# A change to a kernel

A Trainium2 kernel in raw Bass. Each change is traced through the code before it is run; then its result is given, and at the end why.

## The inputs

From the reference program:

~~~python
D_MODEL = 1024
BATCH = 1
SEQ = 128
DEPTH = 2
DEC_BATCH = 1
DEC_SEQ = 256
PAST_LEN = 128
GRID_W = 64
GDN_HEADS = 4
GDN_DK = 128
GDN_DV = 128
GDN_W = GDN_HEADS * GDN_DV
SHORT_CONV = 5
GDN_CHUNK = 64
GLA_HEADS = 4
GLA_DK = 64
GLA_DV = 128
GLA_KW = GLA_HEADS * GLA_DK
GLA_VW = GLA_HEADS * GLA_DV
GLA_RANK = 16
GLA_TAU = 16.0
GLA_CHUNK = 64
DIFF_HEADS = 4
DIFF_DH = 64
DIFF_VD = 2 * DIFF_DH
DIFF_QW = DIFF_HEADS * 2 * DIFF_DH
DIFF_VW = DIFF_HEADS * DIFF_VD
Q_BLOCK = 128
ROPE_THETA = 10000.0
MIX_W = 512
N_BRANCH = 3
N_EXPERTS = 16
N_GROUPS = 4
GROUP_SIZE = N_EXPERTS // N_GROUPS
TOP_K = 2
D_FF = 512
ALPHA = (2 * DEPTH) ** 0.25
BETA_INIT = (8 * DEPTH) ** -0.25
EPS = 1e-6
IN_SIZES = (3 * GDN_W, GDN_W, 2 * GDN_HEADS, 2 * GDN_HEADS,
            GLA_KW, GLA_KW, GLA_VW, GLA_VW, 2 * GLA_RANK,
            DIFF_QW, DIFF_QW, DIFF_VW, N_BRANCH * D_MODEL)
IN_SPLITS = tuple(sum(IN_SIZES[:i + 1]) for i in range(len(IN_SIZES) - 1))
D_IN = sum(IN_SIZES)
~~~

The reference program's inputs, by name, type and shape:

~~~text
x_prompt: float32 [1, 128, 1024]
x_sample: float32 [1, 256, 1024]
c: float32 [1, 1024]
state_gdn: float32 [1, 2, 2, 4, 128, 128]
state_gla: float32 [1, 2, 2, 4, 64, 128]
cache_k: float32 [1, 2, 128, 4, 128]
cache_v: float32 [1, 2, 128, 4, 128]
c_ctx: float32 [1024]
w_mod: float32 [2, 1024, 6144]
b_mod: float32 [2, 6144]
w_in: float32 [2, 1024, 8240]
gdn_conv: float32 [2, 5, 1536]
gdn_a_log: float32 [2, 2, 4]
gdn_dt_bias: float32 [2, 2, 4]
gdn_norm: float32 [2, 128]
gla_w_gate: float32 [2, 2, 16, 256]
gla_b_gate: float32 [2, 2, 256]
gla_norm: float32 [2, 128]
diff_lambda: float32 [2, 4, 64]
diff_norm: float32 [2, 128]
w_branch: float32 [2, 3, 512, 1024]
w_out: float32 [2, 1024, 1024]
ln_g: float32 [2, 2, 1024]
ln_b: float32 [2, 2, 1024]
router_w: float32 [1024, 16]
router_b: float32 [16]
exp_w_gate: float32 [2, 16, 1024, 512]
exp_w_up: float32 [2, 16, 1024, 512]
exp_w_down: float32 [2, 16, 512, 1024]
~~~

## The kernel

This version passes the check below. Parts that the changes do not touch are left out, as marked.

~~~python
from contextlib import ExitStack
import concourse.bass as bass
import numpy as np
from concourse import mybir
F32 = mybir.dt.float32
U32 = mybir.dt.uint32
ALU = mybir.AluOpType
ACT = mybir.ActivationFunctionType
AX = mybir.AxisListType
P = 128
D = 1024
KC = D // P
DEPTH = 2
SEQ, DEC = 128, 256
T = (SEQ + DEC) // P
TOK = T * P
H = 4
W5 = 512
GLA_DK = 64
HALF = 64
# ... lines 21 to 25 left out
E = 16
NG = 4
ALPHA = (2 * DEPTH) ** 0.25
EPS = 1e-6
TAU = 16.0
DIR = 2
LEVELS = 7
CW = TOK + 2
# ... lines 34 to 40 stand in the diff
    return 0.8 - 0.6 * float(np.exp(-0.3 * l))
def constants():
    k, i = np.arange(P)[:, None], np.arange(P)[None, :]
    same = (k // HALF) == (i // HALF)
    mats = dict(ident=k == i, tri0=k <= i, tri1=k >= i, ones=np.ones((P, P)))
# ... lines 46 to 49 left out
    base = i // HALF * HALF
    for d in range(DIR):
        upto = lambda t: same & ((k <= t) if d == 0 else (k >= t))
        ref = base + (HALF // 2 if d == 0 else HALF // 2 - 1)
        mats[f"sum{d}"] = upto(i)
# ... lines 55 to 60 stand in the diff
    cols["sel"] = sel
    e, f = np.arange(4)[:, None], np.arange(4)[None, :]
    cols["before"] = np.broadcast_to((f < e).astype(np.float32).reshape(1, 16), (P, 16))
    pos = np.arange(DEC)
    inv = np.float32(10000.0) ** (-np.arange(0, 32, 2, dtype=np.float32) / np.float32(32))
    rot = np.zeros((DEC, 2, 2, 2, 16), np.float32)
    for half, where in enumerate((pos // 64, pos % 64)):
# ... lines 68 to 71 left out
    at, where = 0, {}
# ... lines 73 to 75 left out
    return np.ascontiguousarray(np.concatenate(list(cols.values()), axis=1), np.float32), where
# ... lines 77 to 88 left out
def program(nc, a, consts, y_prompt, y_sample, new_gdn, new_gla, new_k, new_v):
    order = weight_stream()
    place = {key: n for n, key in enumerate(order)}
    _, cwhere = constants()
    with ExitStack() as ctx:
        def sb(name, width, parts=P):
            return ctx.enter_context(nc.sbuf_tensor(name, [parts, width], F32))
        sems = {}
        def sem(name):
            if name not in sems:
                sems[name] = ctx.enter_context(nc.semaphore(name))
            return sems[name]
        cst = sb("cst", sum(w for _, w in cwhere.values()))
        x = sb("x", T * D)
        xt = sb("xt", KC * TOK)
# ... lines 104 to 110 stand in the diff
        rbias = sb("rbias", E)
        wsmall = sb("wsmall", DEPTH * KC * 48)
        convrow = sb("convrow", DEPTH * P, 12 * TAPS)
        convc = sb("convc", 12 * TAPS)
# ... lines 115 to 125 stand in the diff
        tail = shared[:, 10752:13312]
        lnp, mtmp = tail[:, 0:2 * D], tail[:, 2 * D:]
        mrow = late[:, T * D:T * D + 2 * W5]
        ckv = tail[:, 0:2 * W5]
        u_gdn = shared[:, 6144:13312]
        u_gla = shared[:, 0:6144]
        u_att = proj
        banks = [ctx.enter_context(nc.psum_tensor(f"bank{b}", [P, W5], F32)) for b in range(8)]
        bank_full = [sem(f"bank{b}_full") for b in range(8)]
        bank_free = [sem(f"bank{b}_free") for b in range(8)]
        slot_in = [sem(f"slot{s}_in") for s in range(RING)]
        def c(name, a0=None, a1=None):
            at, w = cwhere[name]
            return cst[:, at + (a0 or 0):at + (w if a1 is None else a1)]
        def fan(ap, n):
            return ap.unsqueeze(1).broadcast_to([ap.shape[0], n, ap.shape[-1]])
        def wide(ap, w):
            return ap.unsqueeze(2).broadcast_to([ap.shape[0], ap.shape[1], w])
        xv = x[:, :].rearrange("p (t d) -> p t d", t=T)
        xtv = xt[:, :].rearrange("p (k t) -> p k t", k=KC)
# ... lines 146 to 154 left out
        yacc = proj[:, T * D:].rearrange("p (t d) -> p t d", t=T)
        ktok = late[:, 0:T * W5].rearrange("p (t w) -> p t w", t=T)
        vtok = late[:, T * W5:2 * T * W5].rearrange("p (t w) -> p t w", t=T)
        dqv = late[:, 0:T * W5].rearrange("p (t w) -> p t w", t=T)
        dkv = late[:, T * W5:2 * T * W5].rearrange("p (t w) -> p t w", t=T)
        dvv = late[:, 2 * T * W5:].rearrange("p (t w) -> p t w", t=T)
        mg = late[:, 0:T * D].rearrange("p (t d) -> p t d", t=T)
        ov = otok[:, :].rearrange("p (t w) -> p t w", t=T)
        ring_in = [ring[:, s * CHUNK_W:(s + 1) * CHUNK_W].rearrange("p (k n) -> p k n", k=KC) for s in range(RING)]
# ... lines 164 to 175 stand in the diff
        chunk_end = {}
        def take(pe, key):
            b = turn[0] % 8
            turn[0] += 1
# ... lines 180 to 199 stand in the diff
            at = (d * len(GD) + GD[name]) * W5
            return u_gdn[:, at:at + W5] if h is None else u_gdn[:, at + h * P:at + (h + 1) * P]
        def square(m):
# ... lines 203 to 226 left out
        def dp(s):
            return u_att[:, 3584 + s * KEYS:3584 + (s + 1) * KEYS]
        def dw(i):
# ... lines 230 to 235 stand in the diff
            act.wait_ge(sem("conv_done"), l * 12 + m + 1)
            act.activation(qk[:, m, 0:CW], conv_out(m), ACT.Silu).then_inc(sem("silu_done"), 1)
        def gate_in(act, name, l, v):
# ... lines 239 to 244 stand in the diff
        def branch_ot(act, l, br):
            for h in range(H):
                ps, free = full(act, ("ot", l, br, h))
                act.activation(ot[:, br * 4 + h, :], ps[:, 0:TOK], ACT.Copy).then_inc(free, 1)
        block = ctx.enter_context(nc.Block())
        def batch(l, p, d):
# ... lines 251 to 256 stand in the diff
            pe.transpose(ps[:, 0:16], crow[0:16, :], c("ident")[0:16, 0:16]).then_inc(ready, 1)
            drained(pe, "cond")
            scv = scol[:, :].rearrange("p (c k) -> p k c", c=2)
            def tokens_product(key, l, w_of, width=W5, scale_key=None):
                for t in range(T):
                    ps, ready = take(pe, (key, l, t))
# ... lines 263 to 266 left out
            def transpose_x(l, which):
# ... lines 268 to 278 left out
                drained(pe, ("xt", l, which, KC - 1))
# ... lines 280 to 286 left out
            def modulation(l, first):
                for j in range(first, first + 7):
                    if j < first + 6:
                        ps, ready = take(pe, ("mod", l, j))
                        slot = arrived(pe, ("mod", l, j))
# ... lines 292 to 312 left out
            for l in range(DEPTH):
# ... lines 314 to 318 left out
                for m in range(12):
                    ps, ready = take(pe, ("qkv", l, m))
                    slot = arrived(pe, ("qkv", l, m // 4))
# ... lines 322 to 337 left out
                for name in ("z",):
                    slot = arrived(pe, (name, l, 0))
# ... lines 340 to 516 left out
                for name in ("dq", "dk", "dv"):
                    slot = arrived(pe, (name, l, 0))
# ... lines 519 to 567 left out
                for s in range(3):
                    for half in range(2):
                        slot = arrived(pe, ("merge", l, 2 * s + half))
                        tokens_product(("mergel", 2 * s + half), l, lambda k: ring_in[slot][:, k, :])
                        chunk_end["merge", l, 2 * s + half] = (("mergel", 2 * s + half), l, T - 1)
                    slot = arrived(pe, ("branch", l, s))
# ... lines 574 to 583 left out
                for k in range(KC):
                    ps, ready = take(pe, ("mixt", l, k))
                    if k == 0:
                        drained(pe, ("branch", l, 2, T - 1, 1))
                        pe.wait_ge(sem("mixed"), l + 1)
# ... lines 589 to 591 left out
                drained(pe, ("mixt", l, KC - 1))
                for half in range(2):
                    slot = arrived(pe, ("out", l, half))
# ... lines 595 to 598 left out
                ps, ready = take(pe, ("router", l))
                pe.wait_ge(sem("router_in"), 32)
                for t in range(T):
                    for k in range(KC):
# ... lines 603 to 642 stand in the diff
            sp.dma_start(cst[:, :], consts).then_inc(sem("consts_in"), 16)
            sp.dma_start(crow[0:8, :], a["c_ctx"].rearrange("(k p) -> k p", p=P)).then_inc(sem("cond_in"), 16)
            sp.dma_start(crow[8:16, :], a["c"].rearrange("b (k p) -> (b k) p", p=P)).then_inc(sem("cond_in"), 16)
            sp.dma_start(xv[:, 0, :], a["x_prompt"][0]).then_inc(sem("x_in"), 16)
            sp.dma_start(xv[:, 1:3, :], a["x_sample"][0].rearrange("(t p) d -> p t d", p=P)).then_inc(sem("x_in"), 16)
            rows = lambda w: w.rearrange("(k p) n -> p k n", p=P)
            source = {
# ... lines 650 to 660 left out
            def load(key, e=None):
                name, l, j = key
                slot = place[key] % RING
                dst = (ring_dn if name in ("branch", "down") else ring_in)[slot]
                sp.dma_start(dst, source[name](l, j if e is None else e)).then_inc(slot_in[slot], 16)
            def reusable(key):
                n = place[key] - RING
                if n < 0:
# ... lines 669 to 676 stand in the diff
                for key in order[place["mod", l, 0]:place["gate", l, 0]]:
                    if key[0] == "mod":
                        j = key[2]
                        if l or j > 1:
                            drained(sp, ("mod", l, j - 2) if j > 1 else ("mod", l - 1, 10 + j))
                        sp.dma_start(brow[0:2, j % 2 * W5:(j % 2 + 1) * W5],
                                     a["b_mod"][l, j * W5:(j + 1) * W5].partition_broadcast(2))\
                            .then_inc(sem(f"bias_row{j % 2}_in"), 16)
                    reusable(key)
                    load(key)
# ... lines 687 to 696 stand in the diff
            def link(ins):
                steps[0] += 1
                ins.then_inc(sem("pool_steps"), 1)
                pool.wait_ge(sem("pool_steps"), steps[0])
            for l in range(DEPTH):
                pin = sem(f"params{l}_in")
# ... lines 703 to 724 left out
            link(pool.memset(s_gla[:, :], 0.0))
            pool.wait_ge(sem("gate_w_in"), 64)
            link(pool.memset(small[:, 1000:1001], 0.0))
            pool.memset(small[:, 1001:1002], 0.0).then_inc(sem("fixed_set"), 1)
            for l in range(DEPTH):
                if l:
                    pool.wait_ge(sem("mixed"), l)
                for at in (0, 130, 388):
                    ins = pool.memset(qk[:, :, at:at + 2], 0.0)
                    if at == 388:
                        ins.then_inc(sem("pads"), 1)
                def ln_params(which):
                    if which:
# ... lines 738 to 740 left out
                    for i, name in enumerate(("ln_g", "ln_b")):
                        pool.dma_start(lnp[:, i * D:(i + 1) * D], a[name][l, which].partition_broadcast(P)).then_inc(sem("ln_in"), 16)
# ... lines 743 to 765 left out
                for p, tiles in enumerate(PAIRS):
                    for d, t in enumerate(tiles):
# ... lines 768 to 778 left out
                        pool.tensor_tensor(gd(d, "m").rearrange("p (h i) -> p h i", h=H), fan(c("ident"), H),
                                           wide(col(BETA + t * 8 + d * 4, 4), P), ALU.mult).then_inc(sem("gdn_rows"), 1)
# ... lines 781 to 796 left out
                for d in range(DIR):
                    for hh in range(2):
                        if l:
                            full(pool, ("gla_inter", l - 1, 2, d, 1))
                        rows_ = slice(hh * 64, hh * 64 + 64)
# ... lines 802 to 811 left out
                for d in range(DIR):
                    drained(pool, ("gla_ds", l, 0, d, 1))
                    for hh in range(2):
                        rows_ = slice(hh * 64, hh * 64 + 64)
# ... lines 816 to 834 left out
        def _(act):
            steps = [0]
            def link(ins):
                steps[0] += 1
                ins.then_inc(sem("act_steps"), 1)
                act.wait_ge(sem("act_steps"), steps[0])
# ... lines 841 to 853 left out
            for l in range(DEPTH):
# ... lines 855 to 859 left out
                            act.wait_ge(sem("mixed"), l)
# ... lines 861 to 923 left out
                for p in range(3):
# ... lines 925 to 939 left out
                    for hh in range(2):
                        ins = act.activation(gl_qz[hh * 64:hh * 64 + 64, hh * W5:(hh + 1) * W5], ps[hh * 64:hh * 64 + 64, :], ACT.Copy)
# ... lines 942 to 953 left out
                act.activation(col(LAM, 2), col(LAM, 2), ACT.Exp).then_inc(sem("lam_exp"), 1)
                for t in range(T + 1):
                    ps, free = full(act, ("kt", l, t))
                    act.activation(dk_all[:, :, t * P:(t + 1) * P], ps[:, :].rearrange("p (h i) -> p h i", h=H), ACT.Copy).then_inc(free, 1)
                for t in range(T):
# ... lines 959 to 963 left out
                    for s in range(2):
                        ins = act.activation(u_att[s * 64:s * 64 + 64, s * W5:(s + 1) * W5], ps[s * 64:s * 64 + 64, :], ACT.Copy)
                    ins.then_inc(free, 1)
                    nk = P if t == 0 else KEYS
                    for hh in range(H + 1):
                        if hh < H:
                            n = (l * T + t) * H + hh
                            for s in range(2):
                                ps, free = full(act, ("sc", l, t, hh, s))
                                act.wait_ge(sem("neg_max"), 2 * n + s + 1)
                                act.activation(dp(s)[:, 0:nk], ps[:, 0:nk], ACT.Exp, bias=col(NM + s, 1), scale=DH ** -0.5,
                                               accum_out=col(SUMP + s, 1)).then_inc(free, 1)
                        if hh:
# ... lines 977 to 981 left out
                            act.activation(dwt(n % 2)[:, 0:nk], ps[:, 0:nk], ACT.Copy).then_inc(free, 1)
                branch_root(act, l, 2)
                branch_ot(act, l, 2)
                for s in range(3):
                    for half in range(2):
                        for t in range(T):
# ... lines 988 to 992 left out
                            act.activation(mg[:, t, half * W5:(half + 1) * W5], ps[:, :], ACT.Sigmoid).then_inc(free, 1)
                for k in range(KC):
                    ps, free = full(act, ("mixt", l, k))
                    act.activation(xtv[:, k, :], ps[:, 0:TOK], ACT.Copy).then_inc(free, 1)
                root(RS, T, "ln", l * 2 + 1)
# ... lines 998 to 1007 stand in the diff
            steps = [0]
            def link(ins):
                steps[0] += 1
                ins.then_inc(sem("dve_steps"), 1)
                dve.wait_ge(sem("dve_steps"), steps[0])
            def layer_norm(l, which):
                n = l * 2 + which
                for t in range(T):
                    for half in range(2):
                        ins = dve.bn_stats(col(ST + half * 6, 6), xv[:, t, half * W5:(half + 1) * W5])
                        link(ins)
                    link(dve.bn_aggr(col(MV + 2 * t, 2), col(ST, 12)))
                    ins = dve.tensor_scalar(col(RS + t, 1), col(MV + 2 * t + 1, 1), EPS, None, ALU.add)
                    if t < T - 1:
                        link(ins)
                ins.then_inc(sem("ln_var"), 1)
# ... lines 1024 to 1030 left out
                for t in range(T):
                    dve.tensor_tensor(xv[:, t, :], xv[:, t, :], lnp[:, D:2 * D], ALU.add).then_inc(sem("x_ready"), 1)
            def modulate(l, which):
                shift, scale = (0, 8) if which == 0 else (24, 32)
                for k in range(KC):
# ... lines 1036 to 1038 left out
                    dve.tensor_scalar(xtv[:, k, SEQ:], ps[:, SEQ:TOK], modv[:, scale + k, 1:2], modv[:, shift + k, 1:2],
                                      ALU.mult, ALU.add).then_inc(free, 1)
            def finish(l, br):
# ... lines 1042 to 1045 left out
                dve.tensor_scalar(col(SS, 12), col(SS, 12), 1.0 / P, EPS, ALU.mult, ALU.add).then_inc(sem("branch_var"), 1)
# ... lines 1047 to 1056 left out
            def mod_out(l, i):
# ... lines 1058 to 1060 left out
                dst = modt[:, i * 8:(i + 1) * 8]
# ... lines 1062 to 1078 left out
            for l in range(DEPTH):
# ... lines 1080 to 1085 left out
                for m in range(12):
# ... lines 1087 to 1091 left out
                    for k in range(1, TAPS):
                        ins = dve.scalar_tensor_tensor(out=tmp, in0=qk[:, m, k:k + CW], scalar=convc[:, 12 * k + m:12 * k + m + 1],
# ... lines 1094 to 1107 left out
                for m in range(8):
                    if m < 4:
                        ins = dve.scalar_tensor_tensor(out=qk[:, m, 0:CW], in0=qk[:, m, 0:CW], scalar=P ** -0.5, in1=qnorm(m),
                                                       op0=ALU.mult, op1=ALU.mult)
                    else:
                        ins = dve.tensor_tensor(qk[:, m, 0:CW], qk[:, m, 0:CW], qnorm(m), ALU.mult)
# ... lines 1114 to 1219 left out
                for p, tiles in enumerate(PAIRS):
# ... lines 1221 to 1241 left out
                    for step in range(2):
                        for d, t in enumerate(tiles):
# ... lines 1244 to 1254 left out
                            for hp in range(2):
                                for hh in range(2):
                                    rr, cc = slice(hh * 64, hh * 64 + 64), slice(hp * 256 + hh * P, hp * 256 + hh * P + P)
                                    g0 = (d * 2 + hp) * 2 + ch
                                    ins = dve.scalar_tensor_tensor(out=s[rr, cc], in0=s[rr, cc], scalar=gla_gt(p)[rr, g0:g0 + 1],
# ... lines 1260 to 1317 left out
                for s in range(3):
                    for t in range(T):
                        for half in range(2):
# ... lines 1321 to 1323 left out
                            if s == 0:
                                dve.tensor_tensor(mix[:, t, cut], mg[:, t, cut], ps[:, :], ALU.mult).then_inc(free, 1)
                                drained(dve, ("branch", l, s, t, half))
                            else:
                                dve.tensor_tensor(tmp, mg[:, t, cut], ps[:, :], ALU.mult).then_inc(free, 1)
                                drained(dve, ("branch", l, s, t, half))
                                ins = dve.tensor_tensor(mix[:, t, cut], mix[:, t, cut], tmp, ALU.add)
                                if s == 2 and t == T - 1 and half == 1:
                                    ins.then_inc(sem("mixed"), 1)
                                else:
                                    link(ins)
                for half in range(2):
                    for t in range(T):
# ... lines 1337 to 1339 left out
                        drained(dve, (("outl", half), l, t))
# ... lines 1341 to 1345 left out
                sc, bi, cm, eq, rk, gs, gr = (RTR + at for at in (0, 48, 96, 288, 480, 528, 540))
# ... lines 1347 to 1359 left out
                    link(dve.tensor_tensor(b3, b3, fan(c("before"), n), ALU.mult))
# ... lines 1361 to 1364 left out
                link(dve.tensor_tensor(col(bi, 48), col(bi, 48), col(rk, 48), ALU.mult))
                link(dve.tensor_reduce(col(gs, 12), col(bi, 48).rearrange("p (g f) -> p g f", f=4), AX.X, ALU.add))
                ranks(gs, T, gr)
                link(dve.tensor_scalar(col(gr, 12), col(gr, 12), 0.5, None, ALU.is_lt))
                link(dve.tensor_tensor(col(sc, 48), col(sc, 48), col(rk, 48), ALU.mult))
                link(dve.tensor_tensor(col(sc, 48).rearrange("p (g f) -> p g f", f=4), col(sc, 48).rearrange("p (g f) -> p g f", f=4),
# ... lines 1371 to 1396 stand in the diff
_INS = ["x_prompt", "x_sample", "c", "state_gdn", "state_gla", "cache_k", "cache_v", "c_ctx", "w_mod", "b_mod", "w_in",
        "gdn_conv", "gdn_a_log", "gdn_dt_bias", "gdn_norm", "gla_w_gate", "gla_b_gate", "gla_norm", "diff_lambda",
        "diff_norm", "w_branch", "w_out", "ln_g", "ln_b", "router_w", "router_b", "exp_w_gate", "exp_w_up", "exp_w_down"]
_OUTS = [("y_prompt", (1, SEQ, D)), ("y_sample", (1, DEC, D)), ("new_gdn", (1, DEPTH, 2, H, P, P)),
# ... lines 1401 to 1414 left out
~~~

## The check

Each version is built for the chip and then run in the instruction-level simulator with its race detector on. The run must end, and the outputs must be finite and agree with the reference within bounds. A version can fail by a data race, a semaphore race, a deadlock, NaN or inf, wrong values, a read of memory that it has not written, or a refusal by the build. The simulator fills memory that was never written with NaN and refuses most reads of bytes that still belong to an earlier tile.

## Change 1, to the kernel above

~~~diff
--- before.py
+++ after.py
@@ -34,7 +34,10 @@
 COL = (0, SEQ + 2, SEQ + 2 + P)
 IN_COL = dict(qkv=0, z=1536, ba=2048, gqk=2064, gv=2576, r=3088, lr=3600, dq=3632, dk=4144, dv=4656, merge=5168)
 RING = 3
-LOOP_BANKS = 7
+SLOTS = 64
+MORE = TOK * 2 // SLOTS
+LOOP_BANKS = 6
+EP = E + 2
 CHUNK_W = KC * W5
 PAIRS = ((0, 0), (1, 2), (2, 1))
 def lam_init(l):
@@ -55,6 +58,8 @@
         mats[f"rel{d}"] = upto(i).astype(float) - upto(ref).astype(float)
         mats[f"tail{d}"] = same.astype(float) - upto(i).astype(float)
     cols = {n: np.asarray(m, np.float32) for n, m in mats.items()}
+    cols["before_token"] = (k < i).astype(np.float32)
+    cols["slots"] = np.broadcast_to(np.arange(TOK, dtype=np.float32)[None, :], (P, TOK))
     cols["chunks"] = (k // HALF == np.arange(2)[None, :]).astype(np.float32)
     sel = np.zeros((P, 2 * P), np.float32)
     sel[0, :P], sel[1, P:] = 1.0, 1.0
@@ -104,7 +109,6 @@
         ring = sb("ring", RING * CHUNK_W)
         gate = sb("gate", 2 * D)
         modt = sb("modt", 48 * 2)
-        brow = sb("brow", 2 * W5)
         crow = sb("crow", P, 16)
         scol = sb("scol", 16)
         router = sb("router", KC * E)
@@ -115,11 +119,12 @@
         par = sb("par", DEPTH * 656)
         wgate = sb("wgate", DEPTH * W5, 33)
         lrt = sb("lrt", TOK, 33)
-        small = sb("small", 1100)
+        small = sb("small", 1062 + 408)
         s_gdn = sb("s_gdn", DIR * W5)
         s_gla = sb("s_gla", 2 * DIR * W5)
         qkvp = sb("qkvp", 12 * 390)
         otok = sb("otok", T * W5)
+        brow = otok[:, 0:2 * W5]
         shared = sb("shared", 13312)
         late = shared[:, 0:4608]
         proj = shared[:, 4608:10752]
@@ -164,12 +169,22 @@
         ring_dn = [ring[:, s * CHUNK_W:(s + 1) * CHUNK_W].rearrange("p (m n) -> p m n", m=4) for s in range(RING)]
         smv = wsmall[:, :].rearrange("p (l k n) -> p l k n", l=DEPTH, k=KC)
         rtv = router[:, :].rearrange("p (k e) -> p k e", k=KC)
-        ag = late[:, 0:4 * TOK].rearrange("p (m t) -> p m t", m=4)
-        hact = late[:, 4 * TOK:8 * TOK].rearrange("p (m t) -> p m t", m=4)
+        htok = proj[:, 0:T * D].rearrange("p (t d) -> p t d", t=T)
+        hot = late[:, 0:384].rearrange("p (t u s) -> p t u s", t=T, u=2)
+        hotg = late[:, 384:768].rearrange("p (t u s) -> p t u s", t=T, u=2)
+        xg = [late[:, 768 + v * W5:1280 + v * W5] for v in range(2)]
+        ag = [late[:, 1792 + v * 256:2048 + v * 256] for v in range(2)]
+        hact = [late[:, 2304 + v * 256:2560 + v * 256] for v in range(2)]
+        oe, hott = late[:, 2816:3840], late[:, 3840:4224]
+        m_hot = qkvp[:, 0:192].rearrange("p (t s) -> p t s", t=T)
+        m_hotg = qkvp[:, 192:384].rearrange("p (t s) -> p t s", t=T)
+        m_xg, m_ag, m_hact = qkvp[:, 384:896], qkvp[:, 896:1152], qkvp[:, 1152:1408]
+        m_oe, m_hott = qkvp[:, 1408:2432], qkvp[:, 2432:2816]
+        jobs = ctx.enter_context(nc.sbuf_tensor("jobs", [1, 32], mybir.dt.int32))
         def col(at, n):
             return small[:, at:at + n]
         BETA, GG, GC, TOTC, EGC, ETOT, ETAIL, BEGC = (24 * n for n in range(8))
-        AB, EXPA, LAM, LPROD, SS, RS, NM, SUMP, RP, ST, MV, RTR = 192, 216, 224, 228, 360, 376, 392, 396, 400, 404, 428, 440
+        AB, EXPA, LAM, LPROD, SS, RS, NM, SUMP, RP, ST, MV, RTR, JOB = 192, 216, 224, 228, 360, 376, 392, 396, 400, 404, 428, 440, 1062
         filled = [0] * 8
         fills = {}
         turn = [0]
@@ -180,20 +195,19 @@
             if filled[b]:
                 pe.wait_ge(bank_free[b], filled[b])
             filled[b] += 1
-            fills[key] = (b, filled[b])
+            fills[key] = (b, filled[b], 0)
             return banks[b], bank_full[b]
-        def value(n, e, step):
-            return n if e is None else e * step + n
         def full(eng, key, e=None):
-            b, n = fills[key]
-            eng.wait_ge(bank_full[b], value(n, e, 2))
+            b, n, turn_ = fills[key]
+            eng.wait_ge(bank_full[b], n if e is None else e * turn_ + n)
             return banks[b], bank_free[b]
-        def drained(eng, key, e=None):
-            b, n = fills[key]
-            eng.wait_ge(bank_free[b], value(n, e, 2))
+        def drained(eng, key, e=None, back=0):
+            b, n, turn_ = fills[key]
+            eng.wait_ge(bank_free[b], n - back * turn_ if e is None else e * turn_ + (n - back * turn_))
         def arrived(eng, key, e=None):
             n = place[key]
-            eng.wait_ge(slot_in[n % RING], value(16 * (n // RING + 1), e, 16))
+            first = 16 * (n // RING + 1)
+            eng.wait_ge(slot_in[n % RING], first if e is None else e * 32 + first)
             return n % RING
         GD = dict(dt=0, a=1, lt=2, m=3, x=4, xt=5, y=6)
         def gd(d, name, h=None):
@@ -230,6 +244,20 @@
             return u_att[:, 4352 + i * KEYS:4352 + (i + 1) * KEYS]
         def dwt(i):
             return u_att[:, 5120 + i * KEYS:5120 + (i + 1) * KEYS]
+        MORE_FILLS = 6
+        more_full = [sem(f"more{b}_full") for b in range(2)]
+        more_free = [sem(f"more{b}_free") for b in range(2)]
+        MORE_KEYS = ["xg", "hott", "gate", "up", "down0", "down1"] + [(t, half) for t in range(T) for half in range(2)]
+        def more_at(key):
+            k = MORE_KEYS.index(key)
+            return k % 2, k // 2 + 1
+        def more_filled(eng, key, n):
+            b, use = more_at(key)
+            eng.wait_ge(more_full[b], n * MORE_FILLS + (MORE_FILLS + use))
+            return banks[LOOP_BANKS + b], more_free[b]
+        def more_drained(eng, key, n):
+            b, use = more_at(key)
+            eng.wait_ge(more_free[b], n * MORE_FILLS + (MORE_FILLS + use))
         def level_count(l, p, d, v):
             return ((l * 3 + p) * LEVELS + v) * DIR + d + 1
         def silu(act, l, m):
@@ -239,6 +267,7 @@
             for t in range(T):
                 ps, free = full(act, (name, l, t))
                 act.activation(v[:, t, :], ps[:, :], ACT.Silu).then_inc(free, 1)
+        chosen = col(RTR + 480, 48)
         def branch_root(act, l, br):
             act.wait_ge(sem("branch_var"), l * 3 + br + 1)
             act.activation(col(SS, 12), col(SS, 12), ACT.Sqrt).then_inc(sem("branch_std"), 1)
@@ -251,6 +280,9 @@
             return (l * 3 + p) * 2 + d
         @block.tensor
         def _(pe):
+            for b in range(2):
+                pe.sem_inc(more_full[b], MORE_FILLS)
+                pe.sem_inc(more_free[b], MORE_FILLS)
             pe.wait_ge(sem("consts_in"), 16)
             pe.wait_ge(sem("cond_in"), 32)
             ps, ready = take(pe, "cond")
@@ -603,40 +635,127 @@
                         mm = pe.matmul(ps[:, t * E:(t + 1) * E], xtv[:, k, t * P:(t + 1) * P], rtv[:, k, :],
                                        start=(k == 0), stop=(k == KC - 1))
                 mm.then_inc(ready, 1)
+                for t in range(T):
+                    for half in range(2):
+                        ps, ready = take(pe, ("htok", l, t, half))
+                        for k in range(4):
+                            mm = pe.transpose(ps[:, k * P:(k + 1) * P], xtv[:, half * 4 + k, t * P:(t + 1) * P], c("ident"))
+                        mm.then_inc(ready, 1)
+                ps, ready = take(pe, ("places", l))
+                pe.wait_ge(sem("chosen"), l + 1)
+                for t in range(T):
+                    for t2 in range(t + 1):
+                        pe.matmul(ps[:, t * E:(t + 1) * E], c("before_token" if t2 == t else "ones"),
+                                  chosen[:, t2 * E:(t2 + 1) * E], start=(t2 == 0), stop=(t2 == t))
+                for t in range(T):
+                    mm = pe.matmul(ps[:, T * E:(T + 1) * E], c("ones"), chosen[:, t * E:(t + 1) * E],
+                                   start=(t == 0), stop=(t == T - 1))
+                mm.then_inc(ready, 1)
+                def gather(ps, choice):
+                    for k in range(KC):
+                        for t in range(T):
+                            mm = pe.matmul(ps[:, k * SLOTS:(k + 1) * SLOTS], htok[:, t, k * P:(k + 1) * P], choice(t),
+                                           start=(t == 0), stop=(t == T - 1))
+                    return mm
+                def hidden(ps, slot, tokens_):
+                    for m in range(4):
+                        for k in range(KC):
+                            mm = pe.matmul(ps[:, m * SLOTS:(m + 1) * SLOTS], ring_in[slot][:, k, m * P:(m + 1) * P],
+                                           tokens_[:, k * SLOTS:(k + 1) * SLOTS], start=(k == 0), stop=(k == KC - 1))
+                    return mm
+                def down(ps, rows_, slot, half, act_):
+                    for m in range(4):
+                        mm = pe.matmul(ps[rows_, :], act_[:, m * SLOTS:(m + 1) * SLOTS],
+                                       ring_dn[slot][:, m, half * W5:(half + 1) * W5], start=(m == 0), stop=(m == 3))
+                    return mm
                 base = list(filled)
-                names = [("gatep", l, m) for m in range(4)] + [("upp", l, m) for m in range(4)]
-                names += [("downp", l, t, half) for t in range(T) for half in range(2)]
+                names = [("xg", l, 0), ("xg", l, 1), ("hott", l), ("gatep", l, 0), ("upp", l, 0), ("downp", l, 0, 0), ("downp", l, 0, 1),
+                         ("gatep", l, 1), ("upp", l, 1), ("downp", l, 1, 0), ("downp", l, 1, 1)]
+                names += [("back", l, t, half) for t in range(T) for half in range(2)]
                 for i, key in enumerate(names):
                     b = i % LOOP_BANKS
-                    fills[key] = (b, base[b] + i // LOOP_BANKS + 1)
-                for name, last in (("gate", names[3]), ("up", names[7]), ("down", names[13])):
-                    chunk_end[name, l, 0] = last
-                with pe.Fori(0, E) as e:
+                    fills[key] = (b, base[b] + i // LOOP_BANKS + 1, -(-(len(names) - b) // LOOP_BANKS))
+                for v in range(2):
+                    chunk_end["gate", l, v], chunk_end["up", l, v] = ("gatep", l, v), ("upp", l, v)
+                    chunk_end["down", l, v] = ("downp", l, v, 1)
+                with pe.Fori(0, E // 2) as i:
                     def open_bank(key):
-                        b, n = fills[key]
-                        pe.wait_ge(bank_free[b], e * 2 + (n - 1))
+                        b, n, turn_ = fills[key]
+                        pe.wait_ge(bank_free[b], i * turn_ + (n - 1))
                         return banks[b], bank_full[b]
-                    for name, fill in (("gate", "gatep"), ("up", "upp")):
-                        slot = arrived(pe, (name, l, 0), e)
-                        for m in range(4):
-                            ps, ready = open_bank((fill, l, m))
-                            for k in range(KC):
-                                mm = pe.matmul(ps[:, 0:TOK], ring_in[slot][:, k, m * P:(m + 1) * P], xtv[:, k, :],
-                                               start=(k == 0), stop=(k == KC - 1))
-                            mm.then_inc(ready, 1)
-                    slot = arrived(pe, ("down", l, 0), e)
-                    for m in range(4):
-                        drained(pe, ("upp", l, m), e)
+                    for v in range(2):
+                        ps, ready = open_bank(("xg", l, v))
+                        if v == 0:
+                            pe.wait_ge(sem("choices"), i + (l * (E // 2 + 1) + 1))
+                        gather(ps, lambda t: hot[:, t, v, :]).then_inc(ready, 1)
+                    ps, ready = open_bank(("hott", l))
+                    for t in range(T):
+                        mm = pe.transpose(ps[:, t * P:(t + 1) * P], hotg[:, t, :, :].rearrange("p u s -> p (u s)"), c("ident"))
+                    mm.then_inc(ready, 1)
+                    for v in range(2):
+                        drained(pe, ("xg", l, v), i)
+                        for name, fill in (("gate", "gatep"), ("up", "upp")):
+                            slot = arrived(pe, (name, l, v), i)
+                            ps, ready = open_bank((fill, l, v))
+                            hidden(ps, slot, xg[v]).then_inc(ready, 1)
+                        slot = arrived(pe, ("down", l, v), i)
+                        drained(pe, ("upp", l, v), i)
+                        for half in range(2):
+                            ps, ready = open_bank(("downp", l, v, half))
+                            down(ps, slice(v * SLOTS, (v + 1) * SLOTS), slot, half, hact[v]).then_inc(ready, 1)
+                    drained(pe, ("hott", l), i)
+                    for v in range(2):
+                        for half in range(2):
+                            drained(pe, ("downp", l, v, half), i)
                     for t in range(T):
                         for half in range(2):
-                            ps, ready = open_bank(("downp", l, t, half))
-                            for m in range(4):
-                                mm = pe.matmul(ps[:, :], hact[:, m, t * P:(t + 1) * P],
-                                               ring_dn[slot][:, m, half * W5:(half + 1) * W5],
-                                               start=(m == 0), stop=(m == 3))
-                            mm.then_inc(ready, 1)
+                            ps, ready = open_bank(("back", l, t, half))
+                            pe.matmul(ps[:, :], hott[:, t * P:(t + 1) * P], oe[:, half * W5:(half + 1) * W5],
+                                      start=True, stop=True).then_inc(ready, 1)
                 for b in range(LOOP_BANKS):
-                    filled[b] += 2 * E
+                    filled[b] += E // 2 * -(-(len(names) - b) // LOOP_BANKS)
+                for b in (LOOP_BANKS, LOOP_BANKS + 1):
+                    pe.wait_ge(bank_free[b], filled[b])
+                pe.wait_ge(sem("jobs_listed"), l + 1)
+                count = pe.value_load(jobs[0:1, 30:31], min_val=0, max_val=MORE)
+                with pe.If(count > 0):
+                    before = pe.value_load(jobs[0:1, 31:32], min_val=0, max_val=MORE)
+                    with pe.Fori(0, count) as j:
+                        n = before + j
+                        def more_bank(key):
+                            b, use = more_at(key)
+                            pe.wait_ge(more_free[b], n * MORE_FILLS + (MORE_FILLS + use - 1))
+                            return banks[LOOP_BANKS + b], more_full[b]
+                        def more_arrived(s):
+                            pe.wait_ge(sem(f"more_chunk{s}_in"), n * 16 + 16)
+                            return (place["gate", l, 0] + s) % RING
+                        pe.wait_ge(sem("more_choices"), n + 1)
+                        ps, ready = more_bank("xg")
+                        gather(ps, lambda t: m_hot[:, t, :]).then_inc(ready, 1)
+                        ps, ready = more_bank("hott")
+                        for t in range(T):
+                            mm = pe.transpose(ps[0:SLOTS, t * P:(t + 1) * P], m_hotg[:, t, :], c("ident"))
+                        mm.then_inc(ready, 1)
+                        more_drained(pe, "xg", n)
+                        for s, name in enumerate(("gate", "up")):
+                            slot = more_arrived(s)
+                            ps, ready = more_bank(name)
+                            hidden(ps, slot, m_xg).then_inc(ready, 1)
+                        slot = more_arrived(2)
+                        more_drained(pe, "up", n)
+                        for half in range(2):
+                            ps, ready = more_bank(f"down{half}")
+                            down(ps, slice(0, SLOTS), slot, half, m_hact).then_inc(ready, 1)
+                        for key in ("hott", "down0", "down1"):
+                            more_drained(pe, key, n)
+                        for t in range(T):
+                            for half in range(2):
+                                ps, ready = more_bank((t, half))
+                                pe.matmul(ps[:, :], m_hott[0:SLOTS, t * P:(t + 1) * P], m_oe[0:SLOTS, half * W5:(half + 1) * W5],
+                                          start=True, stop=True).then_inc(ready, 1)
+                        for half in range(2):
+                            more_drained(pe, (T - 1, half), n)
+                pe.sem_inc(sem("experts_done"), 1)
                 turn[0] = 0
         @block.sync
         def _(sp):
@@ -669,8 +788,8 @@
                     return
                 name, l, j = order[n]
                 if name in ("gate", "up", "down"):
-                    b, first = fills[chunk_end[name, l, 0]]
-                    sp.wait_ge(bank_full[b], first + 2 * (E - 1))
+                    b, first, turn_ = fills[chunk_end[name, l, j % 2]]
+                    sp.wait_ge(bank_full[b], first + turn_ * (E // 2 - 1))
                 else:
                     full(sp, chunk_end[order[n]])
             for l in range(DEPTH):
@@ -687,10 +806,30 @@
                 for name in ("gate", "up", "down"):
                     reusable((name, l, 0))
                     load((name, l, 0))
-                with sp.Fori(0, E - 1) as e:
-                    for name in ("gate", "up", "down"):
-                        full(sp, chunk_end[name, l, 0], e)
-                        load((name, l, 0), e + 1)
+                with sp.Fori(0, E // 2 - 1) as i:
+                    for v in range(2):
+                        for name in ("gate", "up", "down"):
+                            full(sp, chunk_end[name, l, v], i)
+                            load((name, l, v), i * 2 + (v + 1))
+                for name in ("gate", "up", "down"):
+                    reusable((name, l, E - 1))
+                    load((name, l, E - 1))
+                for name in ("gate", "up", "down"):
+                    b, first, turn_ = fills[chunk_end[name, l, 1]]
+                    sp.wait_ge(bank_full[b], first + turn_ * (E // 2 - 1))
+                sp.wait_ge(sem("jobs_listed"), l + 1)
+                count = sp.value_load(jobs[0:1, 30:31], min_val=0, max_val=MORE)
+                with sp.If(count > 0):
+                    before = sp.value_load(jobs[0:1, 31:32], min_val=0, max_val=MORE)
+                    with sp.Fori(0, count) as j:
+                        e = sp.value_load(jobs[0:1, bass.ds(j, 1)], min_val=0, max_val=E - 1)
+                        for s, (name, key) in enumerate((("gate", "gate"), ("up", "up"), ("down", "down1"))):
+                            b, use = more_at(key)
+                            sp.wait_ge(more_full[b], (before + j) * MORE_FILLS + use)
+                            slot = (place["gate", l, 0] + s) % RING
+                            dst = (ring_dn if name == "down" else ring_in)[slot]
+                            sp.dma_start(dst, source[name](l, e)).then_inc(sem(f"more_chunk{s}_in"), 16)
+                sp.wait_ge(sem("experts_done"), l + 1)
         @block.gpsimd
         def _(pool):
             steps = [0]
@@ -998,10 +1137,38 @@
                 gates_out(l, 1)
                 ps, free = full(act, ("router", l))
                 act.activation(col(RTR, 48), ps[:, 0:48], ACT.Sigmoid).then_inc(free, 1)
-                with act.Fori(0, E) as e:
-                    for m in range(4):
-                        ps, free = full(act, ("gatep", l, m), e)
-                        act.activation(ag[:, m, :], ps[:, 0:TOK], ACT.Silu).then_inc(free, 1)
+                for t in range(T):
+                    for half in range(2):
+                        ps, free = full(act, ("htok", l, t, half))
+                        act.activation(htok[:, t, half * W5:(half + 1) * W5], ps[:, :], ACT.Copy).then_inc(free, 1)
+                with act.Fori(0, E // 2) as i:
+                    for v in range(2):
+                        ps, free = full(act, ("xg", l, v), i)
+                        act.activation(xg[v], ps[:, :], ACT.Copy).then_inc(free, 1)
+                    ps, free = full(act, ("hott", l), i)
+                    act.activation(hott, ps[:, 0:TOK], ACT.Copy).then_inc(free, 1)
+                    for v in range(2):
+                        rows_ = slice(v * SLOTS, (v + 1) * SLOTS)
+                        ps, free = full(act, ("gatep", l, v), i)
+                        act.activation(ag[v], ps[:, 0:256], ACT.Silu).then_inc(free, 1)
+                        for half in range(2):
+                            ps, free = full(act, ("downp", l, v, half), i)
+                            act.activation(oe[rows_, half * W5:(half + 1) * W5], ps[rows_, :], ACT.Copy).then_inc(free, 1)
+                act.wait_ge(sem("jobs_listed"), l + 1)
+                count = act.value_load(jobs[0:1, 30:31], min_val=0, max_val=MORE)
+                with act.If(count > 0):
+                    before = act.value_load(jobs[0:1, 31:32], min_val=0, max_val=MORE)
+                    with act.Fori(0, count) as j:
+                        n = before + j
+                        ps, free = more_filled(act, "xg", n)
+                        act.activation(m_xg, ps[:, :], ACT.Copy).then_inc(free, 1)
+                        ps, free = more_filled(act, "hott", n)
+                        act.activation(m_hott[0:SLOTS, :], ps[0:SLOTS, 0:TOK], ACT.Copy).then_inc(free, 1)
+                        ps, free = more_filled(act, "gate", n)
+                        act.activation(m_ag, ps[:, 0:256], ACT.Silu).then_inc(free, 1)
+                        for half in range(2):
+                            ps, free = more_filled(act, f"down{half}", n)
+                            act.activation(m_oe[0:SLOTS, half * W5:(half + 1) * W5], ps[0:SLOTS, :], ACT.Copy).then_inc(free, 1)
                 root(RS, T, "ln", l * 2 + 2)
         @block.vector
         def _(dve):
@@ -1371,26 +1538,96 @@
                                        wide(col(gr, 12), 4), ALU.mult))
                 link(dve.tensor_reduce(col(RS, T), col(sc, 48).rearrange("p (t e) -> p t e", t=T), AX.X, ALU.add))
                 link(dve.reciprocal(col(RS, T), col(RS, T)))
-                link(dve.tensor_tensor(col(sc, 48).rearrange("p (t e) -> p t e", t=T), col(sc, 48).rearrange("p (t e) -> p t e", t=T),
-                                       wide(col(RS, T), E), ALU.mult))
-                link(dve.memset(proj[:, T * D:2 * T * D], 0.0))
-                gates3 = col(sc, 48).rearrange("p (t e) -> p t e", t=T)
-                with dve.Fori(0, E) as e:
-                    for m in range(4):
-                        drained(dve, ("gatep", l, m), e)
-                        ps, free = full(dve, ("upp", l, m), e)
-                        dve.tensor_tensor(hact[:, m, :], ag[:, m, :], ps[:, 0:TOK], ALU.mult).then_inc(free, 1)
+                gates = col(cm, T * EP).rearrange("p (t e) -> p t e", t=T)
+                places = col(cm + T * EP, T * EP).rearrange("p (t e) -> p t e", t=T)
+                link(dve.memset(col(cm, T * EP), 0.0))
+                link(dve.memset(col(cm + T * EP, T * EP), -1.0))
+                link(dve.tensor_tensor(gates[:, :, 0:E], col(sc, 48).rearrange("p (t e) -> p t e", t=T), wide(col(RS, T), E), ALU.mult))
+                dve.tensor_scalar(chosen, col(sc, 48), 0.0, None, ALU.is_gt).then_inc(sem("chosen"), 1)
+                dve.memset(proj[:, T * D:2 * T * D], 0.0)
+                ps, free = full(dve, ("places", l))
+                dve.wait_ge(sem("chosen"), l + 1)
+                link(dve.scalar_tensor_tensor(out=col(bi, 48), in0=ps[:, 0:48], scalar=1.0, in1=chosen, op0=ALU.add, op1=ALU.mult))
+                link(dve.tensor_scalar(places[:, :, 0:E], col(bi, 48).rearrange("p (t e) -> p t e", t=T), -1.0, None, ALU.add))
+                num, mor, inc = (small[0:1, RTR + at:RTR + at + E] for at in (0, 16, 32))
+                dve.tensor_copy(num, ps[0:1, 48:64]).then_inc(free, 1)
+                drained(dve, ("places", l))
+                link(dve.tensor_scalar(mor, num, float(SLOTS), None, ALU.is_gt))
+                for s in range(2, TOK // SLOTS):
+                    link(dve.scalar_tensor_tensor(out=mor, in0=num, scalar=float(SLOTS * s), in1=mor, op0=ALU.is_gt, op1=ALU.add))
+                link(dve.tensor_tensor_scan(inc, c("ones")[0:1, 0:E], mor, 0.0, ALU.mult, ALU.add))
+                ja, jb = (small[0:1, at:at + MORE * E].rearrange("p (j e) -> p j e", j=MORE) for at in (JOB, JOB + 192))
+                idx = c("slots")[0:1, 0:MORE]
+                link(dve.tensor_tensor(ja, fan(inc, MORE), wide(idx, E), ALU.is_le))
+                link(dve.tensor_tensor(jb, ja, fan(mor, MORE), ALU.mult))
+                je, jc = small[0:1, JOB + 384:JOB + 396], small[0:1, JOB + 396:JOB + 408]
+                link(dve.tensor_reduce(je, ja, AX.X, ALU.add))
+                link(dve.tensor_scalar(je, je, float(E - 1), None, ALU.min))
+                link(dve.tensor_reduce(jc, jb, AX.X, ALU.add))
+                link(dve.tensor_tensor(jc, idx, jc, ALU.subtract))
+                link(dve.tensor_scalar(jc, jc, 1.0, float(SLOTS), ALU.add, ALU.mult))
+                link(dve.tensor_scalar(jc, jc, float(TOK - SLOTS), 0.0, ALU.min, ALU.max))
+                total = small[0:1, 1060:1061]
+                if l == 0:
+                    link(dve.memset(total, 0.0))
+                else:
+                    dve.wait_ge(sem("experts_done"), l)
+                link(dve.tensor_copy(jobs[0:1, 0:MORE], je))
+                link(dve.tensor_copy(jobs[0:1, MORE:2 * MORE], jc))
+                link(dve.tensor_copy(jobs[0:1, 31:32], total))
+                dve.tensor_copy(jobs[0:1, 30:31], inc[:, E - 1:E]).then_inc(sem("jobs_listed"), 1)
+                link(dve.tensor_tensor(total, total, inc[:, E - 1:E], ALU.add))
+                def choices(i):
+                    for v in range(2):
+                        ins = dve.tensor_tensor(hot[:, :, v, :], fan(c("slots", 0, SLOTS), T),
+                                                places[:, :, bass.ds(i * 2 + v, 1)].broadcast_to([P, T, SLOTS]), ALU.is_equal)
+                    ins.then_inc(sem("hot"), 1)
+                    dve.wait_ge(sem("hot"), i + (l * (E // 2 + 1) + 1))
+                    for v in range(2):
+                        ins = dve.tensor_tensor(hotg[:, :, v, :], hot[:, :, v, :],
+                                                gates[:, :, bass.ds(i * 2 + v, 1)].broadcast_to([P, T, SLOTS]), ALU.mult)
+                    ins.then_inc(sem("choices"), 1)
+                choices(0)
+                with dve.Fori(0, E // 2) as i:
+                    for v in range(2):
+                        drained(dve, ("gatep", l, v), i)
+                        ps, free = full(dve, ("upp", l, v), i)
+                        dve.tensor_tensor(hact[v], ag[v], ps[:, 0:256], ALU.mult).then_inc(free, 1)
+                    full(dve, ("hott", l), i)
+                    choices(i + 1)
                     for t in range(T):
                         for half in range(2):
                             ycut = yacc[:, t, half * W5:(half + 1) * W5]
-                            b, n = fills["downp", l, t, half]
-                            dve.wait_ge(bank_free[b], e * 2 + (n - 2))
-                            ps, free = full(dve, ("downp", l, t, half), e)
-                            dve.scalar_tensor_tensor(out=ycut, in0=ps[:, :], scalar=gates3[:, t, bass.ds(e, 1)],
-                                                     in1=ycut, op0=ALU.mult, op1=ALU.add).then_inc(free, 1)
-                for t in range(T):
-                    b, n = fills["downp", l, t, 1]
-                    dve.wait_ge(bank_free[b], n + 2 * (E - 1))
+                            drained(dve, ("back", l, t, half), i, back=1)
+                            ps, free = full(dve, ("back", l, t, half), i)
+                            dve.tensor_tensor(ycut, ycut, ps[:, :], ALU.add).then_inc(free, 1)
+                for t in range(T):
+                    for half in range(2):
+                        drained(dve, ("back", l, t, half), back=1 - E // 2)
+                count = dve.value_load(jobs[0:1, 30:31], min_val=0, max_val=MORE)
+                with dve.If(count > 0):
+                    before = dve.value_load(jobs[0:1, 31:32], min_val=0, max_val=MORE)
+                    with dve.Fori(0, count) as j:
+                        n = before + j
+                        e = dve.value_load(jobs[0:1, bass.ds(j, 1)], min_val=0, max_val=E - 1)
+                        first = dve.value_load(jobs[0:1, bass.ds(j + MORE, 1)], min_val=0, max_val=TOK - SLOTS)
+                        dve.tensor_tensor(m_hot, fan(c("slots")[:, bass.ds(first, SLOTS)], T),
+                                          places[:, :, bass.ds(e, 1)].broadcast_to([P, T, SLOTS]), ALU.is_equal)\
+                            .then_inc(sem("more_hot"), 1)
+                        dve.wait_ge(sem("more_hot"), n + 1)
+                        dve.tensor_tensor(m_hotg, m_hot, gates[:, :, bass.ds(e, 1)].broadcast_to([P, T, SLOTS]), ALU.mult)\
+                            .then_inc(sem("more_choices"), 1)
+                        more_drained(dve, "gate", n)
+                        ps, free = more_filled(dve, "up", n)
+                        dve.tensor_tensor(m_hact, m_ag, ps[:, 0:256], ALU.mult).then_inc(free, 1)
+                        for t in range(T):
+                            for half in range(2):
+                                ycut = yacc[:, t, half * W5:(half + 1) * W5]
+                                ps, free = more_filled(dve, (t, half), n)
+                                dve.tensor_tensor(ycut, ycut, ps[:, :], ALU.add).then_inc(free, 1)
+                        for half in range(2):
+                            more_drained(dve, (T - 1, half), n)
+                for t in range(T):
                     link(dve.tensor_tensor(yacc[:, t, :], yacc[:, t, :], gatev[:, min(t, 1), :], ALU.mult))
                     link(dve.scalar_tensor_tensor(out=xv[:, t, :], in0=xv[:, t, :], scalar=ALPHA, in1=yacc[:, t, :], op0=ALU.mult, op1=ALU.add))
                 layer_norm(l, 1)
~~~

### Trace

1. The diff, hunk by hunk.
- Constants: SLOTS 64, MORE 12, LOOP_BANKS 6, EP 18; new `before_token` and `slots` columns in `cst`.
- Storage: `brow` becomes `otok[:, 0:1024]`; `small` grows to 1470 columns; `jobs` is a new int32 row.
- Views: `htok` lies in `proj[:, 0:3072]`; `hot`, `hotg`, `xg`, `ag`, `hact`, `oe`, `hott` in `late`; the `m_*` views in `qkvp[:, 0:2816]`.
- Helpers: `fills` becomes a triple; `full`, `drained` and `arrived` are rescaled; `more_full` and `more_free` count from 6 on banks 6 and 7.
- PE: `htok` transposes, `places`, an eight-trip pair loop, a conditional extra loop, `experts_done`.
- SP: paired loads and extra loads. ACT: `htok` copies, loop copies, extra copies.
- DVE: ranks, job list, choices, loop, extra loop.
- The gpsimd block is not changed.

2. Space. `cst` gains 128 + 384 = 512 floats, `small` 370, `jobs` 32, and `brow` gives back 1024. The total falls. In `late`, the ends are 384, 768, 1792, 2304, 2816, 3840, 4224, inside 4608. In `small`, the job list ends at 1062+408 = 1470. `gates` and `places` take 54 columns each from RTR+96, inside the 192 of `cm`. `chosen` is the old `rk`, last read by a linked product. These fit.

3. Loop banks. There are 17 names on 6 banks: banks 0 to 4 get 3 fills per trip, bank 5 gets 2. `xg` 0 and 1 use b0 and b1, `hott` b2, `gatep0` b3, `upp0` b4, `downp00` b5, `downp01` b0, `gatep1` b1, `upp1` b2, `downp10` b3, `downp11` b4, then `back` b5, b0 to b4. Program order matches in each bank. Trip 0 of `back` on b5 waits in DVE for base+2-2 = base; trip 3 waits for base+6, the previous add; trip 7 waits for base+14. The final wait n+7*turn_ is the last fill. The counts agree.

4. Weight slots. For v=1 the place is 3 later, so first is 16 higher and the step is 32. Trip 0 takes counts first and first+16, trip 3 first+96 and first+112, trip 7 first+224 and first+240. SP loads experts 1 to 14 in seven trips, then 15 after `reusable` waits for expert 14, j%2 = 0, at trip 7. That agrees, provided the stream holds all sixteen experts; `weight_stream` is left out.

5. Can the engines block in a trip? PE needs `xg` drained by ACT, then `hact[0]` from DVE, then `oe` from ACT. ACT takes gate 0, down 0, gate 1, down 1; DVE takes up 0, up 1, `hott`, choices, back. No wait points at later work. `choices(i + 1)` overwrites `hot` after `full(dve, ("hott", l), i)`, and that transpose follows both gathers on PE. The last call reads columns 16 and 17, set to -1 and 0. The `choices` values for layer 1 start at 9+1 = 10, after nine increments in layer 0. This closes.

6. Extra counters. "gate" is index 2, so b=0, use=2. Job 0 needs full 6+2 = 8 and free 7 before filling. SP waits for 2 in job 0 and for 8 in job 1, which is job 0's gate fill. Twelve keys give six fills per bank per job, and the last two keys are drained before the next job. The arithmetic closes.

7. Operands. Gather output is [128, 64] per k, 512 columns in all. `down` writes rows 0:64 or 64:128 of one bank, starting at column tile 0 or 64, and ACT reads the same rows. Accumulation groups in `places`, `gather` and `hidden` finish before the next group starts in that bank, so a later start clears no open sum. DVE reads one PSUM operand at a time, as the Trainium skill's PSUM page requires. No illegal operand shows.

8. Who orders the writes of `htok` before the first gather? ACT writes six pieces with `act.activation(htok[:, t, half * W5:(half + 1) * W5], ps[:, :], ACT.Copy).then_inc(free, 1)`. The first `gather` reads every piece, `htok[2]` columns 512:1024 included. The waits before it are `pe.wait_ge(bank_free[b], i * turn_ + (n - 1))` for bank 0 at i=0, which is base[0], and `choices`.

9. Does `choices` carry the ACT order? DVE reaches it through the router sigmoid, `places`, `chosen` and its own links. The sigmoid precedes the `htok` copies in ACT, and no printed DVE wait covers a later ACT increment. `places` is read by DVE only. `chosen`, waited on by PE, comes from the same DVE chain. So this route gives nothing.

10. Does bank 0 carry it? The six `htok` fills take six consecutive banks and `places` a seventh. Bank 0's base count covers all ACT copies only if the last piece, (2, 1), sits in bank 0. If bank 0 holds an earlier piece, ACT may still be writing the later ones; if it holds `places` or the router fill, none of the six is covered. The absolute turn depends on lines left out. Still, layer 0 starts with one `take` for "cond", while `turn[0] = 0` restarts layer 1 without it. With equal takes per layer, (2, 1) can land in bank 0 in at most one layer. The Trainium skill's overview states that engines run in parallel and synchronize only through semaphores. DVE's long chain probably makes the values right, but it orders nothing.

11. The `m_*` views. Layer 1 of the gpsimd block does `pool.wait_ge(sem("mixed"), l)` and then `pool.memset(qk[:, :, at:at + 2], 0.0)` at 0, 130 and 388. `mixed` reaches 1 in layer 0 before the router. The views start at `qkvp` column 0: `m_hot` covers 0:2 and 130:132, and `m_xg` covers 388:390. `qk` is taken to be the view of `qkvp`, whose 12*390 width fits it; that definition is left out. If layer 0 has an overflowing expert, DVE and ACT write these bytes with no printed wait against Pool, and pads set earlier would be lost. The mean load is 768/16 = 48 against 64 slots, so an overflow is plausible but data-dependent.

12. `brow` over `otok`. The bias DMA for mod 6 follows earlier keys in the stream on SP, whose `reusable` waits tie it to consumed chunks. `weight_stream` is left out, so its place cannot be fixed; no finding.

13. Job list rewrite. In layer 1 DVE waits for `experts_done` before writing `jobs`. PE increments it after its loads of count; SP and ACT proceed to work on which layer 1 depends. This closes.

14. Weighing. The loop arithmetic, slots and ranks hold. The first fault met is the `htok` read in the first gather, ordered with ACT only by a bank coincidence that the "cond" fill makes unlikely in both layers. Next is the `qkvp` reuse against Pool's early pads, conditional on overflow, which would also give wrong pads. Both are unordered accesses to the same SBUF bytes. The forecast is a data race, with the takes in unseen lines as the main doubt.

Verdict before the run: it fails with a data race (chance of passing: 17 in 100).

### Result

The version failed with a data race.

~~~text
RaceCondition: Single-core race (core 0)
READ(shared) without proper synchronization with prior op WRITE(shared) which is Activation instruction #273, but this READ is only synchronized with Activation instructions through #272.
Prior Instruction I-7346 : ACT Activation wait:S[bank1_full]>=55 out=[dt.float32@shared_set+7168:[[13312, 128], [1, 512]]] in=[dt.float32@bank1_set:[[512, 128], [1, 512]], 0, 1, 0] func=ActivationFunctionType.Copy  update:S[bank1_free]++1
Current Instruction I-2571 :  PE Matmult out=[dt.float32@bank0_set+256:[[512, 128], [1, 64]]] in=[dt.float32@shared_set+256:[[13312, 128], [1, 64]], dt.float32@shared_set+7168:[[13312, 128], [1, 128]]] start_tensor_calc=False stop_tensor_calc=True tile_size=(128, 128) tile_position=(0, 0) 
~~~

## Trying a fix

Steps 8 to 10 found it: PE's gather on bank0 reads shared column 7168 = 4608+2560, `htok[2]` 512:1024, ordered only through ACT #272, while bank1's copy is #273. PE needs the last copy's free count. Step 11's Pool pads lack `experts_done` too.

~~~diff
--- before.py
+++ after.py
@@ -669,4 +669,5 @@
                                        ring_dn[slot][:, m, half * W5:(half + 1) * W5], start=(m == 0), stop=(m == 3))
                     return mm
+                drained(pe, ("htok", l, T - 1, 1))
                 base = list(filled)
                 names = [("xg", l, 0), ("xg", l, 1), ("hott", l), ("gatep", l, 0), ("upp", l, 0), ("downp", l, 0, 0), ("downp", l, 0, 1),
@@ -869,4 +870,5 @@
                 if l:
                     pool.wait_ge(sem("mixed"), l)
+                    pool.wait_ge(sem("experts_done"), l)
                 for at in (0, 130, 388):
                     ins = pool.memset(qk[:, :, at:at + 2], 0.0)
~~~

ACT writes the six pieces in order, so the last one's `bank_free` count covers them all, in either layer and whatever the banks. ACT needs nothing later from PE for it, so no deadlock. Pool's new wait puts the pads after the extra loop; layer 0's experts likely need nothing from Pool's layer 1. No space changes. The left-out lines may still hide a second fault, likely around `brow` or the extra loop. Chance of passing: 66 in 100.

The patched version passed the check.

The run confirms that the last copy's count on bank 1, which stands for all six, closes the reported race. The patch cures it. Pool's wait was not tested alone, so its need is not proven; it gives up overlap of layer 1's pads with the experts, overflow or not, and rests on the left-out view of `qk`. The patched version was not run on a chip.

## Why change 1 failed

The rule comes from the skill's overview: engines run in parallel and only semaphores order them. A wait on one bank's free count covers an engine's work up to the counted increment, not its later work on another bank. Before the change, the loop's gate and up matmuls read `xtv` and the weight ring directly, so no `htok` copy stood between.

On a chip nothing enforces this order, but `places` and a long linked DVE chain stand between, so a stale read is possible by rule and unlikely by timing; not run.

The trace in hindsight. Steps 8 to 10 decided it: the last `htok` piece, the bank 0 wait, and the DVE chain that carries no ACT order. The message settles the doubt in step 10: the last piece is one bank past the wait. Step 10 rested on left-out takes; its remark that the chain "probably makes the values right" is a guess. Steps 4 and 12 leaned on `weight_stream`, and step 11 on the left-out view of `qk`. The second fault of step 11, Pool pads against the `m_*` views, is shown by neither run. The patched version guards against it: Pool there also waits for `sem("experts_done")`, which PE raises after the extra jobs are drained.

To carry over. When a new buffer is filled through several rotating PSUM banks, check that each reader is ordered after the copy of every piece it reads, for example by a wait, its own or one passed on through another engine, that counts the last of those copies, or the increment of a later compute instruction or drain of the engine that makes them in order; a wait for the reader's own output bank that ends with the copying engine's increment does not by itself cover that engine's later copies from other banks.
